# A change to a kernel

A Trainium2 kernel in Tile. Each change is traced through the code before it is run; then its result is given, and at the end why.

## The inputs

From the reference program:

~~~python
D_MODEL = 1024
BATCH = 1
SEQ = 128
DEPTH = 1
DEC_BATCH = 1
DEC_SEQ = 1024
PAST_LEN = 128
GRID_W = 64
N_ATT_HEADS = 8
DIFF_HEAD_DIM = 64
V_HEAD_DIM = 2 * DIFF_HEAD_DIM
QK_WIDTH = N_ATT_HEADS * 2 * DIFF_HEAD_DIM
D_ATT = N_ATT_HEADS * V_HEAD_DIM
D_LRU = 1024
N_LRU_BLOCKS = 8
LRU_BLOCK = D_LRU // N_LRU_BLOCKS
CONV_WIDTH = 4
LRU_C = 8.0
D_MIX = D_ATT + D_LRU
SPLITS = (QK_WIDTH, 2 * QK_WIDTH, 2 * QK_WIDTH + D_ATT, 2 * QK_WIDTH + 2 * D_ATT, 2 * QK_WIDTH + 2 * D_ATT + D_LRU)
D_IN_TOTAL = 2 * QK_WIDTH + 2 * D_ATT + 2 * D_LRU
ROPE_BASE = 10000.0
Q_BLOCK = 128
EPS = 1e-6
kernel_name = "hybrid_diffattn_rglru_prefix_step"
_drawn_inputs = setup_inputs
def setup_inputs(seed: int = 0) -> dict:
    key = jax.random.key(seed)
    ks = jax.random.split(key, 32)
    f32 = jnp.float32
    nrm = lambda k, s, sc: jax.random.normal(k, s, f32) * sc
    a0 = jax.random.uniform(ks[20], (DEPTH, 2, D_LRU), f32, 0.9, 0.999)
    s0 = a0 ** (1.0 / LRU_C)
    return {
        "x_prompt": nrm(ks[0], (BATCH, SEQ, D_MODEL), 1.0),
        "x_sample": nrm(ks[1], (DEC_BATCH, DEC_SEQ, D_MODEL), 1.0),
        "cache_k": nrm(ks[2], (DEC_BATCH, DEPTH, PAST_LEN, N_ATT_HEADS, 2 * DIFF_HEAD_DIM), 1.0),
        "cache_v": nrm(ks[3], (DEC_BATCH, DEPTH, PAST_LEN, N_ATT_HEADS, V_HEAD_DIM), 1.0),
        "state_lru": nrm(ks[4], (DEC_BATCH, DEPTH, 2, D_LRU), 0.5),
        "c": nrm(ks[5], (DEC_BATCH, D_MODEL), 1.0),
        "c_ctx": nrm(ks[6], (D_MODEL,), 1.0),
        "w_ada": nrm(ks[7], (DEPTH, D_MODEL, 3 * D_MODEL), 0.5 * D_MODEL ** -0.5),
        "b_ada": nrm(ks[8], (DEPTH, 3 * D_MODEL), 0.02),
        "g_pre": 1.0 + nrm(ks[9], (DEPTH, D_MODEL), 0.02),
        "w_in": nrm(ks[10], (DEPTH, D_MODEL, D_IN_TOTAL), D_MODEL ** -0.5),
        "lambda_q1": nrm(ks[11], (DEPTH, DIFF_HEAD_DIM), 0.1),
        "lambda_k1": nrm(ks[12], (DEPTH, DIFF_HEAD_DIM), 0.1),
        "lambda_q2": nrm(ks[13], (DEPTH, DIFF_HEAD_DIM), 0.1),
        "lambda_k2": nrm(ks[14], (DEPTH, DIFF_HEAD_DIM), 0.1),
        "g_subln": 1.0 + nrm(ks[15], (DEPTH, V_HEAD_DIM), 0.02),
        "conv_w": nrm(ks[16], (DEPTH, CONV_WIDTH, D_LRU), CONV_WIDTH ** -0.5),
        "conv_b": nrm(ks[17], (DEPTH, D_LRU), 0.02),
        "w_rgate": nrm(ks[18], (DEPTH, 2, N_LRU_BLOCKS, LRU_BLOCK, LRU_BLOCK), LRU_BLOCK ** -0.5),
        "b_rgate": nrm(ks[19], (DEPTH, 2, D_LRU), 0.02),
        "w_igate": nrm(ks[21], (DEPTH, 2, N_LRU_BLOCKS, LRU_BLOCK, LRU_BLOCK), LRU_BLOCK ** -0.5),
        "b_igate": nrm(ks[22], (DEPTH, 2, D_LRU), 0.02),
        "lru_lambda": jnp.log(s0) - jnp.log1p(-s0),
        "w_out": nrm(ks[23], (DEPTH, D_MIX, D_MODEL), D_MIX ** -0.5),
        "g_post": 1.0 + nrm(ks[24], (DEPTH, D_MODEL), 0.02),
    }
def setup_inputs(seed=0):
    import zlib
    import numpy as np
    out = dict(_drawn_inputs(seed))
    spreads = {}
    factors = {'cache_k': 8.0,
     'cache_v': 8.0,
     'state_lru': 3.653,
     'g_pre': 2.991,
     'lambda_q1': 3.533,
     'lambda_k1': 8.0,
     'lambda_q2': 8.0,
     'lambda_k2': 8.0,
     'g_subln': 26.343,
     'b_rgate': 8.0,
     'b_igate': 7.495,
     'g_post': 22.65}
    for name, (base, spread) in spreads.items():
        noise = np.random.default_rng([zlib.crc32(name.encode()), seed]).standard_normal(out[name].shape)
        drawn = base * np.exp(spread * noise) if base else spread * noise
        out[name] = __import__('jax').numpy.asarray(drawn.astype(out[name].dtype))
    for name, factor in factors.items():
        out[name] = (out[name] * factor).astype(out[name].dtype)
    return out
~~~

## The kernel

This version passes the check below. Parts that the changes do not touch are left out, as marked.

~~~python
from contextlib import ExitStack
import numpy as np
import concourse.bass as bass
import concourse.tile as tile
from concourse import mybir
from concourse._compat import with_exitstack
from concourse.masks import make_identity
F32 = mybir.dt.float32
F32R = mybir.dt.float32r
F16 = mybir.dt.float16
I32 = mybir.dt.int32
AF = mybir.ActivationFunctionType
# ... lines 13 to 16 left out
P = 128
D = 1024
KT = D // P
NH = 8
HD = 64
CTX = 128
LAT = 1024
T = CTX + LAT
CH = 384
NCH = T // CH
KEYS = CTX + LAT
NT = T // P
UW = 1158
UC = UW // 3
ULAT = 130
EPS = 1e-6
# ... lines 33 to 40 stand in the diff
    ("b_ada", 24), ("g_pre", 8), ("conv_w", 32), ("conv_b", 8), ("b_rgate", 16),
    ("b_igate", 16), ("lru_lambda", 16), ("state_lru", 16), ("g_subln", 1), ("cond", 16),
]
VEC_OFF = {}
_o = 0
for _n, _w in VEC_LAYOUT:
    VEC_OFF[_n] = (_o, _o + _w)
    _o += _w
NVEC = _o
@with_exitstack
def hybrid_step_kernel(ctx: ExitStack, tc: tile.TileContext, io):
    nc = tc.nc
    V, S, G, PE = nc.vector, nc.scalar, nc.gpsimd, nc.tensor
    const = ctx.enter_context(tc.tile_pool(name="const", bufs=1))
    dr = ctx.enter_context(tc.tile_pool(name="dr", bufs=1, space=DRAM))
    def f(ap):
        return ap.bitcast(F32)
    def move(out, in_):
        nc.sync.dma_start(out=f(out), in_=f(in_))
    def split_lo(eng, lo, val, hi):
        eng.tensor_tensor(out=lo, in0=val, in1=f(hi), op=ALU.subtract)
    def mm3(out, lh, ll, rh, rl, start, stop):
        PE.matmul(out, lhsT=lh, rhs=rh, start=start, stop=False)
        PE.matmul(out, lhsT=lh, rhs=rl, start=False, stop=False)
        PE.matmul(out, lhsT=ll, rhs=rh, start=False, stop=stop)
    qs = [dr.tile([P, 3, T], F32R, name=f"qs{h}") for h in range(NH)]
    ks = dr.tile([P, 2, NH, T + CTX], F32R, name="ks")
    vs = [dr.tile([P, 2, 2, 10, P], F16, name=f"vs{i}") for i in range(NH // 2)]
    sgs = [dr.tile([P, T], F32, name=f"sgs{h}") for h in range(NH)]
    mixg = [dr.tile([P, len(g), 2, T], F32R, name=f"mix{i}") for i, g in enumerate(GROUPS)]
    mix = {kt: mixg[i][:, j] for i, g in enumerate(GROUPS) for j, kt in enumerate(g)}
    gate_d = dr.tile([2, D], F32, name="gate_d")
    ctx.enter_context(tc.manual_schedule())
    vec = const.tile([P, NVEC], F32, name="vec")
    nc.sync.dma_start(out=vec, in_=io["vecs"])
# ... lines 76 to 78 left out
    ident = const.tile([P, P], F32, name="ident")
    onesf = const.tile([P, P], F32, name="onesf")
    epsc = const.tile([P, 1], F32, name="epsc")
    G.memset(onesf, 1.0)
    G.memset(epsc, EPS)
    make_identity(nc, ident)
    epsh = const.tile([P, NH], F32, name="epsh")
    lam = const.tile([P, 1], F32, name="lam")
    lsig = const.tile([P, 1], F32, name="lsig")
    gsub = const.tile([P, 1], F32, name="gsub")
# ... lines 89 to 96 left out
    def newton(k, x, y, t):
        yi = y.bitcast(I32)
        if k == 1:
            V.tensor_scalar(out=yi, in0=x.bitcast(I32), scalar1=1, scalar2=None, op0=ALU.logical_shift_right)
        elif k == 2:
            V.tensor_scalar(out=yi, in0=yi, scalar1=-1, scalar2=0x5F3759DF, op0=ALU.mult, op1=ALU.add)
        elif k == 3:
            V.tensor_scalar(out=x, in0=x, scalar1=-0.5, scalar2=None, op0=ALU.mult)
        elif k % 3 == 1:
            V.tensor_tensor(out=t, in0=y, in1=y, op=ALU.mult)
        elif k % 3 == 2:
            V.tensor_tensor(out=t, in0=t, in1=x, op=ALU.mult)
# ... lines 109 to 121 stand in the diff
        move(out=kts[h][:, mp], in_=ks[:, mp, h])
    def load_v(h):
        vts[h] = kp.tile([P, 2, 10, P], F16, tag="vt", name=f"vt{h}")
        nc.sync.dma_start(out=vts[h], in_=vs[h // 2][:, h % 2])
    def load_q(n):
        h, i = tiles[n]
        qts[h, i] = kp.tile([P, 3, P], F32R, tag="qt", name=f"qt{h}_{i}", bufs=5)
        move(out=qts[h, i], in_=qs[h][:, :, i * P:(i + 1) * P])
    with ExitStack() as pa:
        psa = pa.enter_context(tc.tile_pool(name="psa", bufs=1, space=PSUM))
        def big(name):
            return psa.tile([P, 3, 512], F32, tag="big", name=name)
        def small(name):
            return psa.tile([P, 512], F32, tag="small", name=name, bufs=5)
        hp = pa.enter_context(tc.tile_pool(name="hp", bufs=1))
        hTh = [hp.tile([P, T], F32R, name=f"hTh{k}") for k in range(KT)]
        hTl = [hp.tile([P, T], F32R, name=f"hTl{k}") for k in range(KT)]
        wp = pa.enter_context(tc.tile_pool(name="wp", bufs=2))
# ... lines 140 to 147 left out
        raws, wts = {}, {}
        cnt = {"load": 0, "split": 0, "tick": 0}
        def w_load():
            i = cnt["load"]
            if i < len(order):
                pair, m = order[i]
                raws[i] = wp.tile([P, KT, P], F32, tag="wraw", name=f"wraw{i}", bufs=3)
                nc.sync.dma_start(out=raws[i], in_=io["w_in"][2 * pair + m])
                cnt["load"] += 1
        def w_split():
            i = cnt["split"]
            if i < len(order):
                pair, m = order[i]
                if m == 0:
                    wts[pair] = tuple(wp.tile([P, 2, KT, P], F32R, tag=t, name=f"{t}{pair}") for t in ("whi", "wlo"))
                hi, lo = wts[pair]
                S.copy(out=hi[:, m], in_=raws[i])
                split_lo(G, lo[:, m], raws[i], hi[:, m])
# ... lines 166 to 168 left out
        def after(d, fn):
            later.setdefault(cnt["tick"] + d, []).append(fn)
        def tick():
            cnt["tick"] += 1
            for fn in later.pop(cnt["tick"], []):
                fn()
        def chunk(acc, pair, m, j, k0=0, k1=KT):
            hi, lo = wts[pair]
            c = slice(j * CH, (j + 1) * CH)
            for k in range(k0, k1):
                mm3(acc[:, :CH], hi[:, m, k], lo[:, m, k], hTh[k][:, c], hTl[k][:, c], k == 0, k == KT - 1)
        with ExitStack() as stp:
            sp = stp.enter_context(tc.tile_pool(name="sp", bufs=1))
            sw = stp.enter_context(tc.tile_pool(name="sw", bufs=2))
            wa, modr = {}, {}
            def load_wa(half, part, b0=0, b1=4):
                c = part * D + half * 512
                for b in range(b0, b1):
                    raw = sw.tile([P, 2, 512], F32, tag="wa", name=f"wa{half}{part}{b}", bufs=8)
                    nc.sync.dma_start(out=raw, in_=io["w_ada"][b * 256:(b + 1) * 256, c:c + 512]
                                      .rearrange("(k p) c -> p k c", p=P))
                    wa[half, part, b] = raw
            load_wa(0, 1)
            load_wa(0, 0, 0, 2)
            xt = [sp.tile([P, T], F32, name=f"xt{k}") for k in range(KT)]
            for k in range(KT):
                nc.sync.dma_start(out=xt[k], in_=io["xT"][:, k])
# ... lines 196 to 199 left out
            nc.sync.dma_start(out=lamv, in_=io["lamv"].to_broadcast([P, 4, HD]))
# ... lines 201 to 205 left out
            S.activation(out=cs, in_=cond, func=AF.Sigmoid)
            V.tensor_tensor(out=cs, in0=cs, in1=cond, op=ALU.mult)
            V.tensor_copy(out=csh, in_=cs)
            split_lo(V, csl, cs, csh)
            V.tensor_scalar(out=gsub, in0=vcol("g_subln"), scalar1=LAM_INIT - 1.0, scalar2=None, op0=ALU.mult)
            ba = VEC_OFF["b_ada"][0]
            gp = vcol("g_pre")
            modp = small("modp")
            ssq = small("ssq")
            rb = big("rb")
            modT = sp.tile([P, 16, 2], F32, name="modT")
            qsum = sp.tile([P, T], F32, name="qsum")
            xc = sp.tile([P, NT], F32, name="xc0")
            yc = sp.tile([P, NT], F32, name="yc0")
            tcol = sp.tile([P, NT], F32, name="tc0")
            def mod(half, part, b0=0, b1=4):
                for b in range(b0, b1):
                    raw = wa.pop((half, part, b))
                    for i in range(2):
                        PE.matmul(modp[0:2], lhsT=cs[:, 2 * b + i], rhs=raw[:, i], start=b == 0 and i == 0,
                                  stop=b == 3 and i == 1)
            def mod_rows(half, part):
                rows = modr[half, part] = sw.tile([2, 512], F32, tag="rows", name=f"rows{half}{part}", bufs=1)
# ... lines 229 to 256 left out
            def sqsum(k):
                sq = qsum if k == 0 else sw.tile([P, T], F32, tag="sq", name=f"sq{k}", bufs=2)
# ... lines 259 to 355 left out
        lp = lp_.enter_context(tc.tile_pool(name="lp", bufs=2, reuse_waits="tile"))
# ... lines 357 to 398 left out
        def gate(n, d, kind):
            b = blk[n]
            gwh, gwl = b["gw"]
            ga = big(f"ga{n}_{d}_{kind}")
            for j in range(3):
                c = slice(j * UC, (j + 1) * UC)
                mm3(ga[:, j, :UC], gwh[:, kind + d], gwl[:, kind + d], b["uh"][:, c], b["ul"][:, c], True, True)
            b0 = VEC_OFF["b_igate" if kind else "b_rgate"][0] + 8 * d + n
            gs = lp.tile([P, UW], F32, tag=f"gs{kind}", name=f"gs{n}_{d}_{kind}")
            S.activation(out=gs.rearrange("p (j c) -> p j c", j=3), in_=ga[:, :, :UC], func=AF.Sigmoid,
                         bias=vec[:, b0:b0 + 1])
            b[d, kind] = gs
# ... lines 411 to 441 left out
        def silu(pool, tag, name, accs):
            sg = pool.tile([P, T], F32, tag=tag, name=name)
# ... lines 444 to 450 left out
        def both(n):
            hf, hb = blk[n]["w", 0], blk[n]["w", 1]
            for a, b in ((0, CTX), (ULAT, ULAT + LAT)):
                G.tensor_tensor(out=hf[:, a:b], in0=hf[:, a:b], in1=hb[:, a:b], op=ALU.add)
        def mixed(n):
            sg, hf = blk[n]["sg"], blk[n]["w", 0]
            for a, b, o in ((0, CTX, 0), (CTX, T, ULAT - CTX)):
                V.tensor_tensor(out=sg[:, a:b], in0=sg[:, a:b], in1=hf[:, a + o:b + o], op=ALU.mult)
        def mix_split(n):
            sg = blk[n]["sg"]
# ... lines 461 to 486 left out
        for n in range(NH):
# ... lines 488 to 510 left out
            sg = silu(lp, "sg", f"lsg{n}", gaccs)
# ... lines 512 to 552 left out
        def cached_keys():
# ... lines 554 to 556 left out
            def send():
                for mp in range(2):
                    for part in range(2):
                        r = 64 * (mp ^ part)
                        move(out=ks[r:r + 64, mp, :, T:],
                             in_=cks[part][64 * mp:64 * mp + 64].rearrange("p (h c) -> p h c", h=NH))
# ... lines 563 to 571 left out
        def qk_block(which, h):
# ... lines 573 to 596 left out
            def send():
                hi, lo = d["hl"]
                if which == 0:
                    for m2 in range(2):
                        for r in (slice(0, 64), slice(64, 128)):
                            move(out=qs[h][r, m2], in_=hi[64 * m2:64 * m2 + 64])
                    move(out=qs[h][:, 2], in_=lo)
                else:
                    for mp in range(2):
                        for part, val in enumerate((hi, lo)):
                            r = 64 * (mp ^ part)
                            move(out=ks[r:r + 64, mp, h, 0:T], in_=val[64 * mp:64 * mp + 64])
# ... lines 609 to 611 left out
        def v_block(pr):
# ... lines 613 to 620 left out
            for t in range(NT):
                acc = small(f"v{pr}_{t}")
                a3 = acc[:, :2 * P].rearrange("p (m c) -> p m c", m=2)
                c = slice(t * P, (t + 1) * P)
                for k in range(KT):
                    mm3(a3, hTh[k][:, c], hTl[k][:, c], hi[:, :, k], lo[:, :, k], k == 0, k == KT - 1)
                for m in range(2):
                    S.copy(out=vf[m][:, t], in_=acc[:, m * P:(m + 1) * P])
                vmax(t)
                if t == 0:
                    for m in range(2):
                        nc.sync.dma_start(out=io["o_v"][:, (2 * pr + m) * P:(2 * pr + m + 1) * P], in_=vf[m][:, 0])
# ... lines 633 to 641 left out
            def peak():
                tp = small(f"vmt{pr}")
                PE.transpose(tp[0:2, :P], vm, ident)
# ... lines 645 to 649 left out
                V.tensor_scalar(out=vb, in0=onesf[0:2], scalar1=vr, scalar2=VSC, op0=ALU.mult, op1=ALU.mult)
            def spread():
                tp = small(f"vmu{pr}")
                PE.transpose(tp[:, 0:2], vb, ident[0:2, 0:2])
                V.tensor_copy(out=sgv, in_=tp[:, 0:2])
                V.scalar_tensor_tensor(out=epsh[:, 2 * pr:2 * pr + 2], in0=sgv, scalar=EPS, in1=sgv, op0=ALU.mult,
                                       op1=ALU.mult)
            def halves():
                d["v16"] = []
                for m in range(2):
                    v16 = lp.tile([P, 2, 10, P], F16, tag="gs2", name=f"v16_{pr}_{m}")
                    S.activation(out=v16[:, 0], in_=vf[m], func=AF.Copy, scale=sgv[:, m:m + 1])
                    V.scalar_tensor_tensor(out=v16[:, 1], in0=vf[m], scalar=sgv[:, m:m + 1], in1=v16[:, 0],
                                           op0=ALU.mult, op1=ALU.subtract)
                    d["v16"].append(v16)
            def send():
                for m in range(2):
                    nc.sync.dma_start(out=vs[pr][:, m], in_=d["v16"][m])
# ... lines 668 to 671 left out
            after(4, send)
        grow = {}
        def gate_step(i):
            half, k = divmod(i, KT)
            c = slice(half * 512, (half + 1) * 512)
            if k % 2 == 0:
                grow["raw"] = lp.tile([P, 2, 512], F32, tag="sg", name=f"gwa{i}")
                nc.sync.dma_start(out=grow["raw"], in_=io["w_ada"][k * P:(k + 2) * P, 2 * D + half * 512:2 * D + half * 512 + 512]
                                  .rearrange("(k p) c -> p k c", p=P))
            raw = grow["raw"][:, k % 2]
            def split():
                hi = grow["hi"] = lp.tile([P, 512], F32R, tag="gwh", name=f"gwah{i}", bufs=1)
                lo = grow["lo"] = lp.tile([P, 512], F32R, tag="gwl", name=f"gwal{i}", bufs=1)
                S.copy(out=hi, in_=raw)
                split_lo(V, lo, raw, hi)
            def mult():
                if k == 0:
                    grow["acc"] = small(f"gacc{half}")
                acc = grow["acc"]
                mm3(acc[0:2], csh[:, k], csl[:, k], grow["hi"], grow["lo"], k == 0, k == KT - 1)
                if k == KT - 1:
                    b_ = lp.tile([2, 2, 512], F32, tag="gw", name=f"gb{half}", bufs=1)
                    nc.sync.dma_start(out=b_[:, 0], in_=io["b_gate"][:, c].to_broadcast([2, 512]))
                    nc.sync.dma_start(out=b_[:, 1], in_=io["g_post"][:, c].to_broadcast([2, 512]))
                    V.tensor_tensor(out=b_[:, 0], in0=acc[0:2], in1=b_[:, 0], op=ALU.add)
                    V.tensor_tensor(out=b_[:, 0], in0=b_[:, 0], in1=b_[:, 1], op=ALU.mult)
                    nc.sync.dma_start(out=gate_d[:, c], in_=b_[:, 0])
# ... lines 699 to 702 left out
        for pr in range(NH // 2):
# ... lines 704 to 707 left out
        def g_block(pool, h):
            gaccs = []
            for j in range(NCH):
                acc = small(f"ga{h}_{j}")
                chunk(acc, 12 + h // 2, h % 2, j)
                gaccs.append(acc)
# ... lines 714 to 716 left out
            sg = silu(pool, "sg", f"sg{h}", gaccs)
            silu_mult(sg, gaccs)
            after(1, lambda: nc.sync.dma_start(out=sgs[h], in_=sg))
        g_block(lp, 0)
        for _ in range(3):
            tick()
        lp_.close()
        kp = ctx.enter_context(tc.tile_pool(name="kp", bufs=2, side="right", reuse_waits="tile"))
        gp_ = pa.enter_context(tc.tile_pool(name="gp", bufs=2, reuse_waits="tile"))
        for n in range(2):
            load_k(0, n)
# ... lines 728 to 735 stand in the diff
    with ExitStack() as pb:
        psb = pb.enter_context(tc.tile_pool(name="psb", bufs=2, space=PSUM))
        op = pb.enter_context(tc.tile_pool(name="op", bufs=1, reuse_waits="tile"))
        acc_o = [op.tile([P, D], F32, name=f"acc{t}") for t in range(NT)]
        def big(name):
            return psb.tile([P, 3, 512], F32, tag="big", name=name)
# ... lines 742 to 786 stand in the diff
                return (0, CTX) if i == 0 else (CTX, KEYS)
            def scores(n, mp):
                h, i = tiles[n]
                key0, nk = geom(i)
# ... lines 791 to 797 stand in the diff
                w_ = min(CH, nk)
                sps = big(f"s{n}_{mp}")
                rows = slice(64 * mp, 64 * mp + 64)
                qt, kt_ = qts[h, i], kts[h]
                for j in range(nk // w_):
                    c = slice(key0 + j * w_, key0 + (j + 1) * w_)
                    PE.matmul(sps[:, j, :w_], lhsT=qt[:, mp], rhs=kt_[:, mp, c], start=True, stop=False)
                    PE.matmul(sps[:, j, :w_], lhsT=qt[rows, 2], rhs=kt_[rows, mp, c], start=False, stop=True)
                sv = sps[:, :nk // w_, :w_]
                V.tensor_reduce(out=d["mx"][:, mp:mp + 1], in_=sv, axis=AX.XY, op=ALU.max, negate=True)
                if mp == 0:
                    V.tensor_scalar(out=d["mx"][:, 0:1], in0=d["mx"][:, 0:1], scalar1=lsig, scalar2=None, op0=ALU.add)
                e_ = kp.tile([P, KEYS], F32, tag=f"e{mp}", name=f"e{n}_{mp}")
                S.activation(out=e_[:, :nk].rearrange("p (j c) -> p j c", c=w_), in_=sv, func=AF.Exp,
                             bias=d["mx"][:, mp:mp + 1], accum_out=total)
                d["e", mp] = e_[:, :nk]
            def recip(n):
                d = st[n]
                h, i = tiles[n]
                d["fa"] = kb.tile([P, 1], F32, tag="fa", name=f"fa{n}", bufs=4)
                V.reciprocal(out=d["fa"], in_=d["sm"])
                V.scalar_tensor_tensor(out=d["fa"], in0=d["fa"], scalar=lam, in1=kqs[h][:, i:i + 1], op0=ALU.mult,
                                       op1=ALU.mult)
            def combine(n):
                d = st[n]
                h, i = tiles[n]
                nk = geom(i)[1]
                e0, e1 = d["e", 0], d["e", 1]
                V.scalar_tensor_tensor(out=e1, in0=e1, scalar=d["fa"], in1=e0, op0=ALU.mult, op1=ALU.subtract)
                a16 = kp.tile([P, 2 * KEYS], F16, tag="a16", name=f"a16_{n}")
                S.copy(out=a16[:, 0:nk], in_=e1)
                G.tensor_tensor(out=a16[:, nk:2 * nk], in0=e1, in1=a16[:, 0:nk], op=ALU.subtract)
                d["t16"] = kb.tile([P, 2 * NT, P], F16, tag="t16", name=f"t16_{n}", bufs=5)
                nc.sync.dma_start_transpose(out=d["t16"][:, :2 * nk // P], in_=a16[:, :2 * nk])
# ... lines 832 to 838 stand in the diff
                for j in range(nkt):
                    vj = 0 if i == 0 else j + 1
# ... lines 841 to 977 stand in the diff
                xr = res.pop(t)
                r0 = kb.tile([P, 1], F32, tag="fa", name=f"r0{t}", bufs=4)
                V.reciprocal(out=r0, in_=rt)
                V.tensor_scalar(out=ss, in0=ss, scalar1=1.0 / D, scalar2=EPS, op0=ALU.mult, op1=ALU.add)
                V.tensor_tensor(out=ss, in0=ss, in1=r0, op=ALU.mult)
                V.scalar_tensor_tensor(out=ss, in0=ss, scalar=-0.5, in1=r0, op0=ALU.mult, op1=ALU.mult)
# ... lines 984 to 999 stand in the diff
    inv = (np.float32(10000.0) ** (-np.arange(nf, dtype=np.float32) * np.float32(2.0) / np.float32(half))).astype(np.float32)
    t = np.arange(LAT)
    row = (t // GRID_W).astype(np.float32)
    col = (t % GRID_W).astype(np.float32)
    tab = np.zeros((2, P, LAT), np.float32)
    for p in range(P):
        d = p % HD
        pos = row if d < half else col
        ang = pos * inv[d % nf]
        tab[0, p] = np.cos(ang)
        tab[1, p] = np.sin(ang) * np.float32(-1.0 if (d % half) < nf else 1.0)
    return tab
_OUTS = [("o_p", (CTX, D)), ("o_s", (LAT, D)), ("o_k", (CTX, D)), ("o_v", (CTX, D)), ("o_state", (P, 16))]
def _layouts(inputs):
    a = {k: np.asarray(v) for k, v in inputs.items()}
    fm = lambda v, n: v.reshape(n, P).T
    cond = np.stack([a["c"].reshape(KT, P), a["c_ctx"].reshape(KT, P)], axis=1).reshape(2 * KT, P).T
# ... lines 1017 to 1022 left out
    xp, xs = a["x_prompt"].reshape(CTX, D), a["x_sample"].reshape(LAT, D)
    xT = np.concatenate([xp, xs], axis=0).T.reshape(KT, P, T).transpose(1, 0, 2)
    out = {
        "vecs": np.concatenate([parts[n] for n, _ in VEC_LAYOUT], axis=1),
# ... lines 1027 to 1031 left out
        "w_ada": a["w_ada"].reshape(D, 3 * D),
        "b_gate": a["b_ada"].reshape(1, 3 * D)[:, 2 * D:],
        "g_post": a["g_post"].reshape(1, D),
        "w_in": a["w_in"].reshape(KT, P, 48, P).transpose(2, 1, 0, 3),
        "cache_kT": a["cache_k"].reshape(CTX, NH, P).transpose(2, 1, 0),
        "cache_v": a["cache_v"].reshape(CTX, D),
        "w_rgate": a["w_rgate"].reshape(2, NH, P, P),
        "w_igate": a["w_igate"].reshape(2, NH, P, P),
        "w_out": a["w_out"].reshape(2 * D, D),
    }
    return {k: np.ascontiguousarray(v) for k, v in out.items()}
def kernel(**inputs):
# ... lines 1044 to 1048 left out
    arrays, io = {}, {}
    for name, arr in host.items():
        arrays[f"in_{name}_dram"] = arr
        io[name] = nc.dram_tensor(f"in_{name}_dram", arr.shape, mybir.dt.from_np(arr.dtype), kind="ExternalInput").ap()
    for name, shape in _OUTS:
        io[name] = nc.dram_tensor(f"out_{name}_dram", shape, F32, kind="ExternalOutput").ap()
    with _tile.TileContext(nc) as tc:
        hybrid_step_kernel(tc, io)
    r = _run(nc, [arrays], core_ids=[0]).results[0]
    got = {name: r[f"out_{name}_dram"] for name, _ in _OUTS}
    state = np.ascontiguousarray(got["o_state"].T.reshape(1, 1, 2, D))
    return (got["o_p"].reshape(1, CTX, D), got["o_s"].reshape(1, LAT, D),
            got["o_k"].reshape(1, 1, CTX, NH, P), got["o_v"].reshape(1, 1, CTX, NH, P), state)
~~~

## The check

Each version is built for the chip and then run in the instruction-level simulator with its race detector on. The run must end, and the outputs must be finite and agree with the reference within bounds. A version can fail by a data race, a semaphore race, a deadlock, NaN or inf, wrong values, a read of memory that it has not written, or a refusal by the build. The simulator fills memory that was never written with NaN and refuses most reads of bytes that still belong to an earlier tile. Tile gives a tile its slot at its first write; tiles of one tag take their slots in the order in which the code first writes them, while other ready work may be reordered; a deadlock over slots is found when the kernel is built.

## Change 1, to the kernel above

~~~diff
--- before.py
+++ after.py
@@ -33,8 +33,14 @@
 SC = 32.0
 LAM_INIT = 0.2
 GRID_W = 64
-GROUPS = [(8, 9, 10, 11), (12, 13, 14, 15), (0, 1, 2, 3), (4, 5), (6,)]
-STARTS = (4, 27, 51)
+GROUPS = [(8, 9, 10, 11), (12, 13, 14, 15), (0, 1, 2, 3), (4, 5)]
+DELAYS = (0, 1, 1, 2, 2, 3, 4, 5)
+def _unit_periods():
+    out = []
+    for count, a, b in ((36, 2, 48), (18, 49, 71)):
+        out += [a + u * (b - a) // count for u in range(count)]
+    return out
+UNIT_PERIODS = _unit_periods()
 LAG = 4
 VSC = 2.0 ** 14
 VEC_LAYOUT = [
@@ -109,13 +115,13 @@
         else:
             V.scalar_tensor_tensor(out=y, in0=t, scalar=1.5, in1=y, op0=ALU.add, op1=ALU.mult)
     NEWTON = range(1, 13)
-    tiles = [(h, i) for h in range(NH) for i in range(NT)]
+    tiles = [(h, i) for h in range(NH - 1) for i in range(NT)] + [(NH - 1, i) for i in (3, 4, 5, 6, 7, 8, 1, 2, 0)]
     NTL = len(tiles)
     kts, vts, qts, ots, kqs, st = {}, {}, {}, {}, {}, {}
     wo_raws = {}
-    def load_wo(kt):
-        wo_raws[kt] = kp.tile([P, D], F32, tag="wor", name=f"wor{kt}", bufs=2)
-        nc.sync.dma_start(out=wo_raws[kt], in_=io["w_out"][kt * P:(kt + 1) * P])
+    def load_wo(kt, half):
+        wo_raws[kt, half] = kp.tile([P, 512], F32, tag="wor", name=f"wor{kt}_{half}", bufs=4)
+        nc.sync.dma_start(out=wo_raws[kt, half], in_=io["w_out"][kt * P:(kt + 1) * P, half * 512:(half + 1) * 512])
     def load_k(h, mp):
         if mp == 0:
             kts[h] = kp.tile([P, 2, T + CTX], F32R, tag="kt", name=f"kt{h}")
@@ -728,8 +734,8 @@
         for n in range(4):
             load_q(n)
         load_v(0)
-        load_wo(8)
-        load_wo(9)
+        for kt in GROUPS[0]:
+            load_wo(kt, 0)
         for h in range(1, NH):
             g_block(gp_, h)
         tick()
@@ -742,45 +748,40 @@
         def small(name, tag):
             return psb.tile([P, 512], F32, tag=tag, name=name, bufs=1)
         wts = {}
-        def split_wo(kt):
-            wh = op.tile([P, D], F32R, tag="woh", name=f"woh{kt}", bufs=4)
-            wl = op.tile([P, D], F32R, tag="wol", name=f"wol{kt}", bufs=4)
-            S.copy(out=wh, in_=wo_raws[kt])
-            split_lo(G, wl, wo_raws[kt], wh)
-            wts[kt] = (wh, wl)
+        def split_wo(kt, half, eng=G):
+            wh = op.tile([P, 512], F32R, tag="woh", name=f"woh{kt}_{half}", bufs=8)
+            wl = op.tile([P, 512], F32R, tag="wol", name=f"wol{kt}_{half}", bufs=8)
+            S.copy(out=wh, in_=wo_raws[kt, half])
+            split_lo(eng, wl, wo_raws[kt, half], wh)
+            wts[kt, half] = (wh, wl)
         lts = {}
         def load_lt(g, t):
-            lt = op.tile([P, 4, 2, P], F32R, tag="lt", name=f"lt{g[0]}_{t}", bufs=3)
-            move(out=lt[:, :len(g)].rearrange("p k s c -> p (k s) c"),
-                 in_=mixg[GROUPS.index(g)][:, :, :, t * P:(t + 1) * P].rearrange("p k s c -> p (k s) c"))
-            lts[g, t] = lt
+            lts[g, t] = op.tile([P, 4, 2, P], F32R, tag="lt", name=f"lt{g}_{t}", bufs=4)
+            move(out=lts[g, t].rearrange("p k s c -> p (k s) c"),
+                 in_=mixg[g][:, :, :, t * P:(t + 1) * P].rearrange("p k s c -> p (k s) c"))
+        def load_lt_pair(ts):
+            tile_ = op.tile([P, 2, 4, P], F32R, tag="lt", name=f"lt3_{ts[0]}", bufs=4)
+            for a, t in enumerate(ts):
+                move(out=tile_[:, a], in_=mixg[3][:, :, :, t * P:(t + 1) * P].rearrange("p k s c -> p (k s) c"))
+                lts[3, t] = tile_[:, a].rearrange("p (k s) c -> p k s c", k=2)
         def out_mms(po, g, t, half):
-            lt = lts[g, t]
-            c = slice(half * 512, (half + 1) * 512)
-            for i, kt in enumerate(g):
-                wh, wl = wts[kt]
-                mm3(po, lt[:, i, 0], lt[:, i, 1], wh[:, c], wl[:, c], i == 0, i == len(g) - 1)
+            lt, kts_ = lts[g, t], GROUPS[g]
+            for i, kt in enumerate(kts_):
+                wh, wl = wts[kt, half]
+                mm3(po, lt[:, i, 0], lt[:, i, 1], wh, wl, i == 0, g < 3 and i == len(kts_) - 1)
         def out_mms_last(po, t, half):
-            tc_, c = slice(t * P, (t + 1) * P), slice(half * 512, (half + 1) * 512)
-            for i, (kt, m) in enumerate(((6, last["mix6"]), (7, last["mix7"]))):
-                wh, wl = wts[kt]
-                mm3(po, m[:, 0, tc_], m[:, 1, tc_], wh[:, c], wl[:, c], i == 0, i == 1)
+            tc_ = slice(t * P, (t + 1) * P)
+            for kt in (6, 7):
+                m = last[kt]
+                wh, wl = wts[kt, half]
+                mm3(po, m[:, 0, tc_], m[:, 1, tc_], wh, wl, False, kt == 7)
         def out_evac(po, first, t, half):
             dst = acc_o[t][:, half * 512:(half + 1) * 512]
             if first:
                 S.copy(out=dst, in_=po)
             else:
                 V.tensor_tensor(out=dst, in0=dst, in1=po, op=ALU.add)
-        bank = {"i": 0}
         last = {}
-        def tail_unit(g, t, half):
-            b = bank["i"] = bank["i"] + 1
-            po = big(f"tb{b}")[:, 0] if b % 2 else small(f"tb{b}", "po" if b % 4 else "pv")
-            if g:
-                out_mms(po, g, t, half)
-            else:
-                out_mms_last(po, t, half)
-            out_evac(po, False, t, half)
         with ExitStack() as at:
             kb = at.enter_context(tc.tile_pool(name="kb", bufs=1, reuse_waits="tile"))
             def geom(i):
@@ -791,7 +792,7 @@
                 if mp == 0:
                     st[n] = {"mx": kb.tile([P, 2], F32, tag="mx", name=f"mx{n}", bufs=4),
                              "sm": kb.tile([P, 1], F32, tag="sm", name=f"sm{n}", bufs=4)}
-                    if i == 0:
+                    if n % NT == 0:
                         kqs[h] = kb.tile([P, NT], F32, tag="kq", name=f"kq{h}", bufs=3)
                 d = st[n]
                 total = d["sm"] if mp else kqs[h][:, i:i + 1]
@@ -832,7 +833,7 @@
             def pv(n):
                 h, i = tiles[n]
                 nkt = geom(i)[1] // P
-                if i == 0:
+                if n % NT == 0:
                     ots[h] = kb.tile([P, T], F32, tag="ot", name=f"ot{h}", bufs=2)
                 vt, t16 = vts[h], st[n]["t16"]
                 acc = small(f"pv{n}", "pv")
@@ -841,137 +842,189 @@
                     mm3(acc[:, :P], vt[:, 0, vj], vt[:, 1, vj], t16[:, j], t16[:, nkt + j], j == 0, j == nkt - 1)
                 S.copy(out=ots[h][:, i * P:(i + 1) * P], in_=acc[:, :P])
                 del st[n]
+            heads = {}
+            def head(h):
+                heads[h] = {"y": kb.tile([P, NT], F32, tag="y_", name=f"y_{h}", bufs=2),
+                            "tt": kb.tile([P, NT], F32, tag="tt", name=f"tt{h}", bufs=2),
+                            "xc": kb.tile([P, NT], F32, tag="xc", name=f"xc{h}", bufs=2)}
+            def gates(h):
+                heads[h]["sg"] = kb.tile([P, T], F32, tag="x2", name=f"sga{h}")
+                nc.sync.dma_start(out=heads[h]["sg"], in_=sgs[h])
+            def squares(h, sq, t0, t1):
+                d = heads[h]
+                d["sq"] = sq
+                S.activation(out=sq, in_=ots[h][:, t0 * P:t1 * P], func=AF.Square)
+                kq, tt = kqs[h][:, t0:t1], d["tt"][:, t0:t1]
+                V.tensor_tensor(out=tt, in0=kq, in1=kq, op=ALU.mult)
+                V.tensor_scalar(out=tt, in0=tt, scalar1=epsh[:, h:h + 1], scalar2=None, op0=ALU.mult)
+            def sums(h, t0, t1):
+                d = heads[h]
+                so = small(f"so{h}_{t0}", "pv")
+                for j in range(t1 - t0):
+                    PE.matmul(so[:, j:j + 1], lhsT=d["sq"][:, j * P:(j + 1) * P], rhs=onesf[:, 0:1], start=True, stop=True)
+                V.scalar_tensor_tensor(out=d["xc"][:, t0:t1], in0=so[:, :t1 - t0], scalar=1.0 / P, in1=d["tt"][:, t0:t1],
+                                       op0=ALU.mult, op1=ALU.add)
+            def root(h, k, t0, t1):
+                d = heads[h]
+                newton(k, d["xc"][:, t0:t1], d["y"][:, t0:t1], d["tt"][:, t0:t1])
+            def scale(h, j):
+                d = heads[h]
+                rp = small(f"rp{h}_{j}", "pv")
+                for i in range(3):
+                    PE.matmul(rp[:, i * P:(i + 1) * P], lhsT=d["y"][:, 3 * j + i:3 * j + i + 1].to_broadcast([P, P]), rhs=ident,
+                              start=True, stop=True)
+                ot = ots[h][:, j * CH:(j + 1) * CH]
+                V.scalar_tensor_tensor(out=ot, in0=ot, scalar=gsub, in1=rp[:, :CH], op0=ALU.mult, op1=ALU.mult)
+            def gate(h, eng, c):
+                ot = ots[h][:, c]
+                eng.tensor_tensor(out=ot, in0=ot, in1=heads[h]["sg"][:, c], op=ALU.mult)
+            def store(h, eng, mo, c):
+                ot = ots[h][:, c]
+                S.copy(out=mo[:, 0, c], in_=ot)
+                split_lo(eng, mo[:, 1, c], ot, mo[:, 0, c])
+            whole = slice(0, T)
             def head_end(h):
-                ot = ots[h]
                 d = {}
-                y_ = kb.tile([P, NT], F32, tag="y_", name=f"y_{h}")
-                tt = kb.tile([P, NT], F32, tag="tt", name=f"tt{h}")
-                xc = kb.tile([P, NT], F32, tag="xc", name=f"xc{h}")
-                def squares():
-                    d["mo"] = kb.tile([P, 2, T], F32R, tag="mo", name=f"amo{h}")
-                    d["sq"] = f(d["mo"][:, 0])
-                    if h == NH - 1:
-                        d["sq"] = kp.tile([P, T], F32, tag="a16", name="osq7")
-                    S.activation(out=d["sq"], in_=ot, func=AF.Square)
-                    d["sg"] = kb.tile([P, T], F32, tag="x2", name=f"sga{h}")
-                    nc.sync.dma_start(out=d["sg"], in_=sgs[h])
-                    V.tensor_tensor(out=tt, in0=kqs[h], in1=kqs[h], op=ALU.mult)
-                    V.tensor_scalar(out=tt, in0=tt, scalar1=epsh[:, h:h + 1], scalar2=None, op0=ALU.mult)
-                def sums():
-                    so = small(f"so{h}", "pv")
-                    for j in range(NT):
-                        PE.matmul(so[:, j:j + 1], lhsT=d["sq"][:, j * P:(j + 1) * P], rhs=onesf[:, 0:1], start=True,
-                                  stop=True)
-                    V.scalar_tensor_tensor(out=xc, in0=so[:, :NT], scalar=1.0 / P, in1=tt, op0=ALU.mult, op1=ALU.add)
-                def scale(j):
-                    rp = small(f"rp{h}_{j}", "pv")
-                    for i in range(3):
-                        PE.matmul(rp[:, i * P:(i + 1) * P], lhsT=y_[:, 3 * j + i:3 * j + i + 1].to_broadcast([P, P]), rhs=ident,
-                                  start=True, stop=True)
-                    c = slice(j * CH, (j + 1) * CH)
-                    V.scalar_tensor_tensor(out=ot[:, c], in0=ot[:, c], scalar=gsub, in1=rp[:, :CH], op0=ALU.mult, op1=ALU.mult)
-                def gate(eng):
-                    eng.tensor_tensor(out=ot, in0=ot, in1=d["sg"], op=ALU.mult)
-                def store(eng):
-                    S.copy(out=d["mo"][:, 0], in_=ot)
-                    split_lo(eng, d["mo"][:, 1], ot, d["mo"][:, 0])
-                def send():
-                    if h < NH - 1:
-                        move(out=mix[h], in_=d["mo"])
+                def begin():
+                    head(h)
+                    gates(h)
+                    if h < NH - 2:
+                        d["mo"] = kb.tile([P, 2, T], F32R, tag="mo", name=f"amo{h}")
+                        squares(h, f(d["mo"][:, 0]), 0, NT)
                     else:
-                        last["mix7"] = d["mo"]
-                eng = V if h == NH - 1 else G
-                steps = [(0, squares), (1, sums)]
-                steps += [(2, (lambda k=k: newton(k, xc, y_, tt))) for k in NEWTON]
-                steps += [(3 + j, (lambda j=j: scale(j))) for j in range(3)]
-                steps += [(5, lambda: gate(eng)), (6, lambda: store(eng)), (7, send)]
+                        squares(h, kb.tile([P, T], F32, tag="mo", name=f"osq{h}"), 0, NT)
+                def end(eng):
+                    if h < NH - 2:
+                        store(h, eng, d["mo"], whole)
+                    else:
+                        last[h] = kp.tile([P, 2, T], F32R, tag="kt", name=f"mix{h}")
+                        store(h, eng, last[h], whole)
+                steps = [(0, begin), (1, lambda: sums(h, 0, NT))]
+                steps += [(2, (lambda k=k: root(h, k, 0, NT))) for k in NEWTON]
+                steps += [(3 + j, (lambda j=j: scale(h, j))) for j in range(3)]
+                steps += [(5, lambda: gate(h, G, whole)), (6, lambda: end(G))]
+                if h < NH - 2:
+                    steps += [(7, lambda: move(out=mix[h], in_=d["mo"]))]
                 return steps
+            def third(j):
+                h, t0, t1, c = NH - 1, 3 * j, 3 * j + 3, slice(j * CH, (j + 1) * CH)
+                return ([(lambda: squares(h, kp.tile([P, CH], F32, tag="qt", name=f"osq7_{j}", bufs=5), t0, t1))],
+                        [(lambda: sums(h, t0, t1))] + [(lambda k=k: root(h, k, t0, t1)) for k in NEWTON],
+                        [(lambda: scale(h, j)), (lambda: gate(h, V, c)), (lambda: store(h, V, last[h], c))])
             sched, early = {}, {}
             def at_period(n, fn):
                 sched.setdefault(n, []).append(fn)
+            def before(n, fn):
+                early.setdefault(n, []).append(fn)
+            hs = (0, 1)
+            turn = [(t, hf) for hf in hs for t in range(3)]
+            turn += [(t, hf) for t in range(3, 6) for hf in hs]
+            turn += [(t, hf) for hf in hs for t in range(6, NT)]
+            units = [(g, t, hf) for g in range(3) for t, hf in turn]
             unit_at = {}
-            for g, start in zip(GROUPS, STARTS):
-                for i, kt in enumerate(g):
-                    if kt > 9 or kt < 8:
-                        early.setdefault(start - 5 + i, []).append((lambda kt=kt: load_wo(kt)))
-                    at_period(start - 4 + i, (lambda kt=kt: split_wo(kt)))
-                for t in range(NT):
-                    early.setdefault(start - 3 + 2 * t, []).append((lambda g=g, t=t: load_lt(g, t)))
-                for u in range(2 * NT):
-                    unit_at[start + u] = (g, u // 2, u % 2)
-            for i, kt in enumerate((4, 5, 6, 7)):
-                at_period(67 + i, (lambda kt=kt: load_wo(kt)))
-                at_period(70 + i, (lambda kt=kt: split_wo(kt)))
+            when = {}
+            for u, x in enumerate(units):
+                n = UNIT_PERIODS[u]
+                unit_at.setdefault(n, []).append(x)
+                when[x] = n
+            for hf in hs:
+                for g in range(4):
+                    kts_ = GROUPS[g] if g < 3 else (4, 5, 6, 7)
+                    if g == 0:
+                        for i, kt in enumerate(kts_):
+                            if hf:
+                                before(0, (lambda kt=kt: load_wo(kt, 1)))
+                            at_period(-2 + 2 * hf, (lambda kt=kt, hf=hf, i=i: split_wo(kt, hf, V if i % 2 else G)))
+                        continue
+                    q = when[g - 1, NT - 1, hf]
+                    for i, kt in enumerate(kts_):
+                        before(q - 3 + i if hf == 0 else q - 2 + i, (lambda kt=kt, hf=hf: load_wo(kt, hf)))
+                        if q + 1 < NTL:
+                            at_period(q + 1 + i // 2, (lambda kt=kt, hf=hf: split_wo(kt, hf)))
+            firsts, lasts = {}, {}
+            for g, t, hf in units:
+                firsts.setdefault((g, t), when[g, t, hf])
+                lasts[g, t] = when[g, t, hf]
+            seq = sorted(firsts, key=lambda k: (firsts[k], k))
+            for i, k in enumerate(seq):
+                free = lasts[seq[i - 4]] + 1 if i >= 4 else -2
+                n = max(free, firsts[k] - 3)
+                assert n < firsts[k], (k, n, firsts[k])
+                before(n, (lambda k=k: load_lt(*k)))
+            for a, ts in enumerate(((3, 4), (5, 6), (7, 8), (0, 1))):
+                before(lasts[seq[len(seq) - 4 + a]] + 1, (lambda ts=ts: load_lt_pair(ts)))
+            def run(fns):
+                for fn in fns:
+                    fn()
+            thirds = {}
+            def begin_last():
+                head(NH - 1)
+                last[NH - 1] = kb.tile([P, 2, T], F32R, tag="mo", name="mix7")
+                for j in range(3):
+                    thirds[j] = third(j)
+            at_period(NTL - 2, lambda: (begin_last(), run(thirds[1][0])))
+            before(NTL - 1, lambda: gates(NH - 1))
+            at_period(NTL - 1, lambda: run(thirds[1][1]))
+            at_period(NTL, lambda: run(thirds[1][2]))
             for n in range(-6, 0):
-                for fn in early.get(n, []) + sched.get(n, []):
-                    fn()
-            for t in range(NT):
-                early.setdefault(NTL - 3 + t, []).append((lambda t=t: load_lt(GROUPS[3], t)))
-            pending = None
-            drain = [(GROUPS[3], t, half) for t in range(NT) for half in range(2)]
-            n = 0
-            while n <= NTL + LAG + 8:
-                if pending:
-                    out_evac(*pending)
-                    pending = None
-                for fn in early.get(n, []):
-                    fn()
-                if n == NTL + LAG + 3:
-                    last["mix6"] = kp.tile([P, 2, T], F32R, tag="kt", name="mix6")
-                    move(out=last["mix6"], in_=mix[6])
+                run(early.get(n, []) + sched.get(n, []))
+            pending = []
+            def period(n):
+                for x in pending:
+                    out_evac(*x)
+                del pending[:]
+                run(early.get(n, []))
                 if n < NTL:
-                    h, i = tiles[n]
+                    h = n // NT
                     if n and n + 3 < NTL:
                         load_q(n + 3)
                     if h + 1 < NH:
-                        if i in (2, 4):
-                            load_k(h + 1, (i - 2) // 2)
-                        elif i == 6:
+                        if n % NT in (2, 4):
+                            load_k(h + 1, (n % NT - 2) // 2)
+                        elif n % NT == 6:
                             load_v(h + 1)
                     scores(n, 0)
-                if 0 <= n - LAG < NTL:
-                    pv(n - LAG)
-                    if tiles[n - LAG][1] == NT - 1:
-                        for delay, fn in head_end(tiles[n - LAG][0]):
-                            at_period(n + 1 + delay, fn)
+                m = n - LAG
+                if 0 <= m < NTL:
+                    pv(m)
+                    if m % NT == NT - 1 and m < NTL - 1:
+                        for delay, fn in head_end(m // NT):
+                            at_period(n + 1 + (DELAYS[delay] if m // NT in (3, 5, 6) else delay), fn)
                 if 0 <= n - 1 < NTL:
                     recip(n - 1)
-                if n < NTL:
-                    pass
-                if 0 <= n - 1 < NTL:
                     combine(n - 1)
                 if n < NTL:
                     scores(n, 1)
-                if n in unit_at:
-                    g, t, half = unit_at[n]
-                    po = small(f"po{g[0]}_{t}_{half}", "po")
+                for a, (g, t, half) in enumerate(unit_at.get(n, [])):
+                    if a:
+                        out_evac(*pending.pop())
+                    po = small(f"po{g}_{t}_{half}", "po")
                     out_mms(po, g, t, half)
-                    pending = (po, g is GROUPS[0], t, half)
-                if n >= NTL and drain:
-                    for u in drain[:2]:
-                        tail_unit(*u)
-                    del drain[:2]
-                for fn in sched.get(n, []):
-                    fn()
-                n += 1
-            if pending:
-                out_evac(*pending)
-            gb = kp.tile([P, 2, D], F32, tag="kt", name="gb")
-            for w in range(2):
-                nc.sync.dma_start(out=gb[:, w], in_=gate_d[w:w + 1].to_broadcast([P, D]))
-            fin = {}
+                    pending.append((po, g == 0, t, half))
+                run(sched.get(n, []))
+            for n in range(NTL):
+                period(n)
+            torder = [i for _, i in tiles[-NT:]]
+            gb = {}
+            res, fin = {}, {}
             def residual(t):
-                xr = kp.tile([P, D], F32, tag=f"e{t % 2}", name=f"xr{t}")
+                k = torder.index(t)
+                pool, tag = (kp, f"e{k % 2}") if k < 4 else (kb, "t16")
+                xr = pool.tile([P, D], F32, tag=tag, name=f"xr{t}", bufs=2 if k < 4 else 5)
                 nc.sync.dma_start(out=xr, in_=io["x_prompt"] if t == 0 else io["x_sample"][(t - 1) * P:t * P])
-                return xr
+                res[t] = xr
+            def gate_rows():
+                gb["t"] = kp.tile([P, 2, D], F32, tag="kt", name="gb")
+                for w in range(2):
+                    nc.sync.dma_start(out=gb["t"][:, w], in_=gate_d[w:w + 1].to_broadcast([P, D]))
+                gb["junk"] = kp.tile([P, D], F32, tag="vt", name="junk")
             def finish_stats(t):
-                sq = kb.tile([P, D], F32, tag="x2", name=f"fsq{t}")
                 ss = kb.tile([P, 1], F32, tag="mx", name=f"ss{t}", bufs=4)
-                S.activation(out=sq, in_=acc_o[t], func=AF.Square, accum_out=ss)
+                S.activation(out=gb["junk"], in_=acc_o[t], func=AF.Square, accum_out=ss)
                 rt = kb.tile([P, 1], F32, tag="sm", name=f"frt{t}", bufs=4)
                 S.activation(out=rt, in_=ss, func=AF.Sqrt, scale=1.0 / D, bias=epsc)
                 og = kp.tile([P, D], F32, tag="a16", name=f"og{t}")
-                G.tensor_tensor(out=og, in0=acc_o[t], in1=gb[:, 1 if t == 0 else 0], op=ALU.mult)
+                G.tensor_tensor(out=og, in0=acc_o[t], in1=gb["t"][:, 1 if t == 0 else 0], op=ALU.mult)
                 fin[t] = (ss, rt, og)
             def finish(t):
                 ss, rt, og = fin.pop(t)
@@ -984,16 +1037,55 @@
                 V.scalar_tensor_tensor(out=r0, in0=ss, scalar=1.5, in1=r0, op0=ALU.add, op1=ALU.mult)
                 V.scalar_tensor_tensor(out=xr, in0=og, scalar=r0, in1=xr, op0=ALU.mult, op1=ALU.add)
                 nc.sync.dma_start(out=io["o_p"] if t == 0 else io["o_s"][(t - 1) * P:t * P], in_=xr)
-            res = {t: residual(t) for t in range(4)}
-            for t in range(NT):
-                for half in range(2):
-                    tail_unit(None, t, half)
+            openp = {}
+            def opened(half):
+                b = big(f"open{half}")
+                for a, t in enumerate(torder[:3]):
+                    openp[t, half] = b[:, a]
+                    out_mms(b[:, a], 3, t, half)
+            def closed(t):
+                for half in hs:
+                    out_mms_last(openp[t, half], t, half)
+                    out_evac(openp[t, half], False, t, half)
                 finish_stats(t)
-                if t:
-                    finish(t - 1)
-                    if t + 3 < NT:
-                        res[t + 3] = residual(t + 3)
-            finish(NT - 1)
+            bank = {"i": 0}
+            def whole_unit(t, half):
+                b = bank["i"] = bank["i"] + 1
+                po = big(f"tb{b}")[:, 0] if b % 3 else small(f"tb{b}", "po")
+                out_mms(po, 3, t, half)
+                out_mms_last(po, t, half)
+                out_evac(po, False, t, half)
+            for i, kt in enumerate((4, 5, 6, 7)):
+                split_wo(kt, 1, V if i % 2 else G)
+            period(NTL)
+            opened(0)
+            run(thirds[2][0])
+            period(NTL + 1)
+            gate_rows()
+            opened(1)
+            run(thirds[2][1])
+            period(NTL + 2)
+            for t in torder[:4]:
+                residual(t)
+            closed(torder[0])
+            run(thirds[2][2])
+            period(NTL + 3)
+            run(thirds[0][0])
+            closed(torder[1])
+            finish(torder[0])
+            run(thirds[0][1])
+            load_lt_pair((2,))
+            for t in torder[4:]:
+                residual(t)
+            closed(torder[2])
+            run(thirds[0][2])
+            finish(torder[1])
+            for k, t in enumerate(torder[3:]):
+                for half in hs:
+                    whole_unit(t, half)
+                finish_stats(t)
+                finish(torder[k + 2])
+            finish(torder[-1])
 def _rope_tables():
     half = HD // 2
     nf = half // 2
~~~

### Trace

1. The diff, hunk by hunk.
 - Constants: `GROUPS` loses `(6,)`; `DELAYS` and `UNIT_PERIODS` are new. `mixg` now has four DRAM tiles, the last `[P, 2, 2, T]` for heads 4 and 5.
 - `tiles`: head 7 runs in the order 3..8, 1, 2, 0. `load_wo` takes halves, tag `wor`, 4 slots of 2 KiB.
 - Phase A end: four half loads replace two whole ones.
 - Output helpers: `woh`/`wol` have 8 half slots; `lt` has 4 slots; `load_lt_pair` puts two row tiles of group 3 into one `lt` slot.
 - `kq`/`ot` allocation moves from `i == 0` to `n % NT == 0`.
 - Head end: split into functions; heads 6 and 7 stay in SBUF through `last`.
 - Scheduling: `unit_at`, `when`, `before`, `at_period`, then `period(n)`.
 - Tail: `opened`, `closed`, `whole_unit`, thirds of head 7.

2. Unit periods. The first list is 2+u*46//36 for u=0..35, the second 49+u*22//18 for u=0..17. A group's `turn` has 3+3+6+3+3 = 18 entries, so three groups give 54 units and 36+18 = 54 periods. In a group, (t=8, half 0) has index 14 and (t=8, half 1) has index 17. `when` is therefore 19 and 23 for group 0, 42 and 46 for group 1, 66 and 69 for group 2.

3. Does a `wor` slot get reloaded before its split? For group 1 half 0 (q=19), loads go at 16..19 and splits at 20, 20, 21, 21. Half 1 (q=23) loads at 21, 22, 23, 24 and splits at 24, 24, 25, 25. Each of the latter loads follows the split of the slot four back (20, 20, 21, 21). Group 2: loads 39..42, splits 43, 43, 44, 44; loads 44..47, splits 47, 47, 48, 48. The ordering closes it.

4. Do the `woh` slots free in time? Group 1 half 0 is split from period 20, after the last read of group 0 half 0 at 19; half 1 from 24, after 23. First uses are 25 and 28. Group 2 splits at 43 and 47, after 42 and 46, with first uses at 49 and 52. Closed.

5. Group 3 weights: q=66 gives splits at 67 and 68. Half 1 has q=69, and `if q + 1 < NTL` is 70 < 72, so splits go at 70 and 71 as well. After the loop `split_wo(kt, 1, V if i % 2 else G)` splits half 1 again. Does this block on slots? The first half-1 tiles have no reader on TensorE, because `wts[kt, half]` is overwritten before `opened`. They are releasable after their own `split_lo`, and slots come from a free pool, so four free slots meet four requests. The repetition writes the same values; a deadlock would require strict rotation, which the printed lines do not show.

6. `lt` slots for groups 0 to 2. Row tile t=0 has first and last units 0 and 3; t=3 has 6 and 7; t=6 has 12 and 15. The last uses rise in the order of `seq`. Middle trip: (1,1) first runs at 26, the slot four back, (0,6), ends at 21, so the load is at 23. Last trip: (2,8) first runs at 66, (2,4) ends at 60, so the load is at 63. The asserts hold.

7. Who writes group 2's mix before `load_lt` of (2,0)? Its first unit is at 49, so the load is in `early` of 46. Head 3's last `pv` is m=35 at n=39; its send has delay 7, and `DELAYS[7]` is 5, giving 39+1+5 = 45 in `sched`. Period 45 ends before period 46 begins. Closed, by one period.

8. Who writes group 3's mix before the first `load_lt_pair`? The line is `before(lasts[seq[len(seq) - 4 + a]] + 1, ...)`. `seq` has 27 entries, so a=0 takes entry 23, which is (2, 5). Its last unit is index 11: 49 + 242//18 = 49+13 = 62. The pair (3, 4) is loaded in `early` of period 63.

9. Head 5's send: its last tile is m=53, so `pv` runs at n=57. `at_period(n + 1 + (DELAYS[delay] if m // NT in (3, 5, 6) else delay), fn)` puts `move(out=mix[h], in_=d["mo"])` at 57+1+5 = 63, in `sched`. Head 4, with plain delays, sends at 48+1+7 = 56.

10. Order inside period 63: `period` does `run(early.get(n, []))` near its start and `run(sched.get(n, []))` as its last line. So `load_lt_pair((3, 4))` is written in the code before head 5's send of the same period. The load is `mixg[3][:, :, :, t * P:(t + 1) * P]`, which spans both entries of the group dimension: j=0 is head 4, written at 56, and j=1 is head 5. Does anything else write `mix[5]`? `mix` maps 5 to `mixg[3][:, 1]`; its writer in the printed attention code is that single move, and the recurrent mixer's outputs belong to groups 0 and 1. Dependency tracking orders the later write after the earlier read; it cannot reverse them. The bytes are unwritten when the load reads them.

11. The other pairs go at last uses 67, 68, 69 plus one, that is 68, 69 and 70, and `(2,)` in the tail, all after 63. Only row tiles 3 and 4 are hit, and torder is 3, 4, 5, ..., so `opened(0)` consumes both.

12. Remaining places. `out_mms` with g == 3 leaves `stop` False and `out_mms_last` closes with `kt == 7` and start False; each open sum has its own 512-column bank of `big`, so no second start clears another group's bits. The row slices of `kqs` and `ots` for head 7 match the tile order: its rows 3 to 5 are complete at m=65, before the first third at 70. Other lines of the tail add no earlier event.

13. Weighing: the repeated half-1 split is waste under the free pool. The pair load at 63 against the send at 63 follows from code order on every schedule: head 5's half of rows 3 and 4 of group 3 is read from DRAM never written. The NaN would later spread through `opened`, but the unwritten read is met first. The forecast is a read of unwritten memory.

Verdict before the run: it reads memory that it has not written, or goes out of bounds (chance of passing: 5 in 100).

### Result

The version produced NaN or inf.

~~~text
NonfiniteError: mix3_84 has 32768 nan elements, 50%
~~~

## Trying a fix

Steps 8 to 10 found this fault. `mix3_84` matches `mixg[3]`. One row tile is 128 * 2 * 2 * 128 = 65536 elements, and the 32768 NaN elements, 50%, are head 5's half, sent at 63 after the load for rows 3 and 4 was issued.

~~~diff
--- before.py
+++ after.py
@@ -952,6 +952,7 @@
                 assert n < firsts[k], (k, n, firsts[k])
                 before(n, (lambda k=k: load_lt(*k)))
+            sent = 6 * NT + LAG + DELAYS[7]
             for a, ts in enumerate(((3, 4), (5, 6), (7, 8), (0, 1))):
-                before(lasts[seq[len(seq) - 4 + a]] + 1, (lambda ts=ts: load_lt_pair(ts)))
+                before(max(lasts[seq[len(seq) - 4 + a]], sent) + 1, (lambda ts=ts: load_lt_pair(ts)))
             def run(fns):
                 for fn in fns:
~~~

`sent` is 54 + 4 + 5 = 63, so the first pair loads early in period 64, after head 5's move. The others stay at 68, 69 and 70, and the order of `lt` tiles is unchanged. Group 2 already loads at 46 after its send at 45. No space is added. The tail could hide a second fault, although the reads of head 7's thirds and the slots there recount cleanly, so passing is likely. Chance of passing: 86 in 100.

The patched version passed the check.

The pass confirms that loading the pair (3, 4) in period 64, after head 5's move in 63, removes the NaN; the patched version was not run on a chip. The patch cures the fault and gives up one period of lead on that pair. Group 2's first load, at 46 after a send at 45, is still not tied to its send, but is in order.

## Why change 1 failed

Dependency tracking follows the order in which the code writes the accesses: a load written before the store gets no wait for it, and the later store waits for the load instead. That is Tile's rule; the printed code fixes the order of the two accesses, and the check fills unwritten memory with NaN. Before the change, `early.setdefault(NTL - 3 + t, [])` loaded this group from period 69, after head 5's send at 57 + 1 + 7 = 65. A chip is exposed to the same fault (not run): the load fetches whatever those DRAM bytes held.

The trace in hindsight. Steps 8 to 10 decided it, and they hold. Step 13 and the verdict have the right mechanism but the wrong class: the run was reported as NaN or inf, not as a read of unwritten memory; here the unwritten bytes lay in a DRAM tile, `mix3_84`, and held the simulator's NaN fill. Step 3 checked only groups 1 and 2: in group 3 the first half-1 load is in `early` of period 67, ahead in the code of the split that frees a `wor` slot, in `sched` of 67. The patched version keeps that order, so it was not the fault. Step 5 rested on a guess about slot allocation; the patched version keeps the repeated split of half 1, so that doubt is settled for the build and simulator. Step 10 took the recurrent mixer's writes from left-out lines, and step 12 passed over much of the tail quickly; the pass with only the load's period changed settles both for the simulator.

To carry over. When a software-pipelined schedule derives a load's period from slot release, also compute the period of the store that fills its DRAM source, and for equal periods check which list the period runs first.
